# A change to a kernel

A Trainium2 kernel in raw Bass. Each change is traced through the code before it is run; then its result is given, and at the end why.

## The inputs

From the reference program:

~~~python
D_MODEL = 1024
BATCH = 1
SEQ = 1024
DEPTH = 1
DEC_BATCH = 8
DEC_SEQ = 8
PAST_LEN = 1024
PAGE_SIZE = 128
HEAD_DIM = 64
NSA_HEADS = 8
NSA_KV_HEADS = 2
NSA_GROUP = NSA_HEADS // NSA_KV_HEADS
CMP_BLOCK = 32
CMP_STRIDE = 16
CMP_HIDDEN = 2 * HEAD_DIM
SEL_BLOCK = 64
N_SELECT = 16
WINDOW = 512
FOX_HEADS = 8
N_BUCKETS = 32
MAX_DISTANCE = 128
D_FF = 2816
CONV_W = 3
PLE_DIM = 256
Q_BLOCK = 128
ALPHA = (2.0 * DEPTH) ** 0.25
BETA = (8.0 * DEPTH) ** -0.25
LN_EPS = 1e-5
NSA_Q_W = NSA_HEADS * HEAD_DIM
NSA_KV_W = NSA_KV_HEADS * HEAD_DIM
NSA_GATE_W = NSA_HEADS * 3
FOX_W = FOX_HEADS * HEAD_DIM
IN_SPLITS = (NSA_Q_W, 6 * NSA_KV_W, NSA_GATE_W, FOX_W, FOX_W, FOX_W, FOX_HEADS, D_MODEL, D_MODEL)
D_IN = sum(IN_SPLITS)
kernel_name = "hybrid_nsa_fox_decoder_step"
~~~

The reference program's inputs, by name, type and shape:

~~~text
x_prompt: float32 [1, 1024, 1024]
x_sample: float32 [8, 8, 1024]
p_prompt: float32 [1, 1, 1024, 256]
p_sample: float32 [1, 8, 8, 256]
cache_fox_kv: float32 [1, 80, 128, 2, 8, 64]
cache_fox_logf: float32 [1, 80, 128, 8]
cache_nsa_kv: float32 [1, 80, 128, 4, 2, 64]
state_nsa_win: float32 [1, 8, 512, 2, 2, 64]
state_ffn_conv: float32 [1, 8, 2, 2816]
page_table: int32 [8, 8]
w_in: float32 [1, 1024, 4896]
b_forget: float32 [1, 8]
nsa_cmp_pe: float32 [1, 2, 32, 64]
nsa_cmp_w1: float32 [1, 2, 32, 64, 128]
nsa_cmp_w2: float32 [1, 2, 128, 64]
rel_bias: float32 [32, 8]
w_branch_a: float32 [1, 512, 1024]
w_branch_b: float32 [1, 512, 1024]
w_out: float32 [1, 1024, 1024]
ln1_g: float32 [1, 1024]
ln1_b: float32 [1, 1024]
ln2_g: float32 [1, 1024]
ln2_b: float32 [1, 1024]
w_ffn_up: float32 [1, 1024, 2816]
w_ffn_gate: float32 [1, 1024, 2816]
ffn_conv_w: float32 [1, 3, 2816]
ffn_conv_b: float32 [1, 2816]
w_ffn_down: float32 [1, 2816, 1024]
w_ple: float32 [1, 256, 1024]
w_ple_gate: float32 [1, 1024, 1024]
~~~

## The kernel

This version passes the check below. Parts that the changes do not touch are left out, as marked.

~~~python
from contextlib import ExitStack
import concourse.bass as bass
from concourse import mybir
F32 = mybir.dt.float32
I32 = mybir.dt.int32
ALU = mybir.AluOpType
ACT = mybir.ActivationFunctionType
P = 128
D = 1024
KD = D // P
T = 1024
NREQ, TQ = 8, 8
# ... lines 13 to 17 left out
RP = NT * P
NTP = T // P
HD = 64
# ... lines 21 to 23 left out
WINDOW = 512
# ... lines 25 to 28 left out
ALPHA = 2.0 ** 0.25
# ... lines 30 to 32 left out
FLOOR = 1.0e29
# ... lines 34 to 38 left out
NDIST = 1160
# ... lines 40 to 42 left out
CMP, SLC, WIN, FOX = 0, 1, 2, 3
def split(w, n=512):
    return [(s, min(n, w - s)) for s in range(0, w, n)]
class Core:
    def __init__(self, nc, dram, ctx):
        self.nc, self.dram, self.ctx, self.live = nc, dram, ctx, []
        self.ps = ctx.enter_context(nc.psum_tensor("ps", [P, 8, 512], F32))
        self.bank = self.ps[:].rearrange("p b n -> p (b n)")
# ... lines 51 to 58 left out
        return self.nc.dram_tensor(name, shape, F32, kind="Internal").ap()
def view(arena, a, *shape, rows=P):
    n = 1
    for w in shape:
        n *= w
    flat = arena[0:rows, a:a + n]
    if len(shape) == 1:
        return flat
    names = " ".join("abcde"[:len(shape)])
    return flat.rearrange(f"p ({names}) -> p {names}", **{"abcde"[j]: w for j, w in enumerate(shape[:-1])})
class EarlyLayout:
    def __init__(self, arena):
        self.w_rows = view(arena, 0, KD, W_N)
        self.fk = view(arena, 24064, FW)
        self.x_rows = view(arena, 25600, 2, D)
        self.kv4, self.win_gate = view(arena, 31744, 2, 512), view(arena, 32768, 2, 288)
        self.onehot, self.rev = view(arena, 0, 2 * NDIST, rows=33), view(arena, 2320, 2 * NDIST, rows=8)
        self.w1, self.w2, self.pe = view(arena, 4640, 2, 16, P), view(arena, 8736, 2, HD), view(arena, 8864, 2, 16)
        self.rawT, self.hid, self.raw = view(arena, 8896, 4, 8, 64), view(arena, 10944, 2, 2, CMP_N), view(arena, 11196, 4, 4, 2, HD)
        self.neg_c = view(arena, 13244, T, rows=8)
        self.table, self.bf, self.one = view(arena, 15616, 8, rows=33), view(arena, 15624, 8), view(arena, 15632, 1)
        self.logfT = view(arena, 25600, RP, rows=8)
        self.gate_steps = [view(arena, 26752 + NT * 8 * j, NT, 8) for j in range(6)]
        self.pe_sums = view(arena, 27184, 2, P)
        self.logf_pages, self.past = view(arena, 24576, NPAGE, NREQ * 8), view(arena, 32256, PAST + NREQ * TQ, rows=NREQ * 8)
        self.ff = view(arena, 33344, NT, 8)
        self.bias_slc = view(arena, 0, 2, 2, T)
        self.bias_fox, self.diag_fox, self.causal = view(arena, 4224, 2, 2, T), view(arena, 8320, 2, 4, P), view(arena, 9344, P)
# ... lines 87 to 93 stand in the diff
    place = keep.qfT if kind == FOX else keep.qT
    return place[:, g, 0:KD * P].rearrange("p (k n) -> p k n", k=KD)
def query_weights(eng, keep, io, g):
    w_in = io["w_in"][0].rearrange("(k p) f -> p k f", p=P)
    for kvh in range(NKVH):
        c = C_NQ + kvh * NG * HD + g * HD
        eng.dma_start(query_place(keep, SLC, g)[:, :, kvh * HD:(kvh + 1) * HD], w_in[:, :, c:c + HD]).then_inc(keep.wn_in[g], 16)
    eng.dma_start(query_place(keep, FOX, g), w_in[:, :, C_FQ + g * P:C_FQ + (g + 1) * P]).then_inc(keep.wf_in[g], 16)
def slc_bias(eng, at, io, turn, there):
    for j in range(2):
        for half in range(2):
            eng.dma_start(at.bias_slc[:, half, j, :], bias_tile(io, half * NG + 2 * turn + j, False, P - T, P, T)).then_inc(there[j], 16)
PIECES = ((0, 512), (512, 800), (800, 1312), (1312, W_N))
def turn_blocks(nc, out, rows):
    m, n = rows.shape[0], rows.shape[1] // P
    for q in range(4):
        for z in range(m // 32):
            ins = nc.vector.transpose(out[q * 32:(q + 1) * 32, :, z * 32:(z + 1) * 32],
                                      rows[z * 32:(z + 1) * 32, :].rearrange("p (c w) -> p c w", c=n)[:, :, q * 32:(q + 1) * 32])
    return ins
def project_rows(k, keep, io):
    nc, ps, bank = k.nc, k.ps, k.bank
    at = keep.early
    w_rows, x_rows, kv4, win_gate, fk = at.w_rows, at.x_rows, at.kv4, at.win_gate, at.fk
    keep.wn_in, keep.wf_in = k.sems(*(f"wn{g}_in" for g in range(NG))), k.sems(*(f"wf{g}_in" for g in range(NG)))
# ... lines 119 to 127 left out
    keep.stored, keep.fk_stored = stored, fk_stored
    keep.rows_staged, keep.rows_multiplied, keep.pool_copied = (kv4_staged, win_staged, fk_staged, fv_staged), fv_ready, pool_copied
    ids_in, keep.pages_in = k.sems("ids_in", "logf_pages_in")
    cache_pages = io["cache_fox_logf"].shape[1]
    pages = [(b, p) for b in range(NREQ) for p in range(NPAGE)]
    tiles = [(i * P, min(P, R - i * P)) for i in range(NT)]
    def rows_sync(sp):
# ... lines 135 to 142 left out
        sp.dma_start(keep.ident[:], io["c_ident"]).then_inc(const_in, 16)
# ... lines 144 to 152 left out
        for i, (t0, m) in enumerate(tiles):
# ... lines 154 to 167 left out
            sp.dma_start(io["o_fox_kv"][rows, FW:2 * FW], keep.fv[0:m, i, :] if i < NTP else keep.v_new[0:m, 0:FW]).then_inc(stored[i % 2], 16)
# ... lines 169 to 202 left out
        for i, (t0, m) in enumerate(tiles):
# ... lines 204 to 221 left out
    def rows_scalar(act):
        act.wait_ge(x_turned, 1)
        nc.scalar.copy(keep.xT[:, 0:4, 0:P], ps[:, 6, :].rearrange("p (c n) -> p c n", c=4)).then_inc(first_a, 1)
        for i, (t0, m) in enumerate(tiles):
# ... lines 226 to 231 left out
            nc.scalar.copy(kv4[0:m, i % 2, :], ps[0:m, b, :]).then_inc(kv4_staged, 1)
            act.wait_ge(win_ready, i + 1)
            nc.scalar.copy(win_gate[0:m, i % 2, :], ps[0:m, b + 1, 0:288]).then_inc(win_staged, 1)
    def rows_vector(dve):
        dve.wait_ge(x_turned, 2)
        nc.vector.tensor_copy(keep.xT[:, 4:8, 0:P], ps[:, 7, :].rearrange("p (c n) -> p c n", c=4)).then_inc(first_b, 1)
        for i, (t0, m) in enumerate(tiles):
# ... lines 239 to 253 left out
            keys = keep.keyT[:, :, t0:t0 + m] if i < NTP else keep.newT[:, 4:6, :]
# ... lines 255 to 262 left out
        for i, (t0, m) in enumerate(tiles):
# ... lines 264 to 271 left out
    row = io["bias_rows"][h if isinstance(h, int) else bass.ds(h, 1)]
# ... lines 273 to 281 left out
        mm = pe.matmul(out[:, kv:kv + 1], cw.pe_sums[:, kv, :], cw.one, start=True, stop=True)
# ... lines 283 to 294 left out
        mm = pe.matmul(out[0:CMP_N, HD + h * HD:HD + (h + 1) * HD], cw.hid[:, 1, h, :], cw.w2[:, 1, :], start=True, stop=True)
    return mm
def prepare_prompt(k, keep, io, rows):
    nc, ps, bank = k.nc, k.ps, k.bank
    rows_sync, rows_tensor, rows_scalar, rows_vector, rows_gpsimd = rows
    LOW, HIGH = 0, 7
    with ExitStack() as local:
# ... lines 302 to 306 left out
        keep.slc_in = k.sems("slc0_bias_in", "slc1_bias_in")
# ... lines 308 to 319 left out
        pieces = split(2 * NDIST, 464)
# ... lines 321 to 435 left out
        def _(act):
            rows_scalar(act)
            def save(g):
                act.wait_ge(nsa_ready, g + 1)
                nc.scalar.activation(keep.qT[:, g, 0:726].rearrange("p (b n) -> p b n", b=2), ps[:, 4:6, 0:363], ACT.Copy, scale=SCALE)
                nc.scalar.activation(keep.qT[:, g, 726:R], ps[:, 6, 0:R - 726], ACT.Copy, scale=SCALE).then_inc(nsa_saved, 1)
            act.wait_ge(z_done, 3)
            nc.scalar.activation(e[:], neg_abs[:], ACT.Exp).then_inc(act_done, 1)
            act.wait_ge(act_done, 1)
            nc.scalar.activation(ln[:], e[:], ACT.Ln, bias=1.0).then_inc(act_done, 1)
            nc.scalar.activation(keep.gates[:], keep.gates[:], ACT.Sigmoid).then_inc(act_done, 1)
            for n, (s, w_) in enumerate(pieces):
                act.wait_ge(table_ready, n + 1)
                nc.scalar.copy(rev[:, s:s + w_], ps[0:8, (LOW, HIGH)[n % 2], 0:w_]).then_inc(rev_done, 1)
            act.wait_ge(rev_done, len(pieces))
# ... lines 451 to 455 left out
            for s in range(0, NT, 4):
                m = min(4, NT - s)
                act.wait_ge(logf_turned, s // 4 + 1)
                nc.scalar.copy(logfT[:, s * P:(s + m) * P], ps[0:8, (HIGH, LOW)[s // 4 % 2], 0:m * P]).then_inc(logfT_done, 1)
            save(1)
            for c in (0, 2):
                act.wait_ge(raw_turned, c + 1)
                nc.scalar.copy(cw.rawT[:, c], ps[:, HIGH, :].rearrange("p (m f) -> p f m", f=8)).then_inc(rawT_a, 1)
            save(2)
            act.wait_ge(pages_turned, 1)
            nc.scalar.copy(past[:, 0:512], ps[0:NREQ * 8, LOW, :]).then_inc(past_a, 1)
            act.wait_ge(hid_ready, 1)
            act.wait_ge(pb_saved, 1)
            for kv in range(2):
                nc.scalar.activation(cw.hid[:, kv].rearrange("p h n -> p (h n)"),
                                     ps[:, HIGH, kv * 2 * CMP_N:(kv + 1) * 2 * CMP_N], ACT.Gelu_apprx_tanh,
                                     bias=keep.cmp_bias[:, kv:kv + 1]).then_inc(hid_saved, 1)
            save(3)
        @block.vector
        def _(dve):
            rows_vector(dve)
            n = [0]
            def step(ins):
                n[0] += 1
                ins.then_inc(dve_step, 1)
                dve.wait_ge(dve_step, n[0])
            def save(g):
                dve.wait_ge(fox_ready, g + 1)
                nc.vector.tensor_scalar(keep.qfT[:, g, 0:726].rearrange("p (b n) -> p b n", b=2), ps[:, 1:3, 0:363], SCALE, None, ALU.mult)
                nc.vector.tensor_scalar(keep.qfT[:, g, 726:R], ps[:, 3, 0:R - 726], SCALE, None, ALU.mult).then_inc(fox_saved, 1)
            dve.wait_ge(bias_in, 48)
            dve.wait_ge(keep.pool_copied, 4 * NT)
            nc.vector.tensor_tensor(z[:], keep.ff[:], bf[:].rearrange("p (o h) -> p o h", o=1).broadcast_to([P, NT, 8]),
                                    ALU.add).then_inc(z_done, 1)
            dve.wait_ge(z_done, 1)
            nc.vector.tensor_scalar(neg_abs[:], z[:], -1.0, None, ALU.mult).then_inc(z_done, 1)
# ... lines 492 to 507 left out
            for l in range(16):
                for kv in range(2):
# ... lines 510 to 514 left out
                    else:
                        nc.vector.scalar_tensor_tensor(out=acc, in0=row, scalar=weight, in1=acc, op0=ALU.mult,
                                                       op1=ALU.add).then_inc(pe_weighted, 1)
# ... lines 518 to 529 left out
            nc.vector.tensor_tensor_scan(past[:, 0:PAST + TQ], one[0:NREQ * 8].broadcast_to([NREQ * 8, PAST + TQ]), past[:, 0:PAST + TQ], 0.0,
                                         ALU.mult, ALU.subtract).then_inc(past_set, 1)
            dve.wait_ge(past_set, 1)
            nc.vector.tensor_copy(past[:, PAST + TQ:].rearrange("p (b t) -> p b t", t=TQ),
                                  past[:, PAST:PAST + TQ].rearrange("p (o t) -> p o t", o=1).broadcast_to([NREQ * 8, NREQ - 1, TQ])).then_inc(past_set, 1)
# ... lines 535 to 576 stand in the diff
        at = keep.early
        bias_slc, bias_win, bias_fox, diag_fox, causal = at.bias_slc, at.bias_win, at.bias_fox, at.diag_fox, at.causal
        probs, probs_cmp, nmax, sums = at.probs, at.probs_cmp, at.nmax, at.sums
        spare = keep.xT[:].rearrange("p c n -> p (c n)")
        probsT = spare[:, 0:8 * T].rearrange("p (b t h j q) -> p b t h j q", b=2, t=NTP, h=2, j=2)
        probsT_cmp = spare[:, 8 * T:9 * T].rearrange("p (b t h j q) -> p b t h j q", b=2, t=1, h=2, j=2)
        (mask_in, win_in, fox_in, scores_ready, half_max, logits_done, exp_done, guarded, inverse_ready,
         diag_ready, normed, turned_a, turned_b, saved_a, saved_b, pv_done, nsa_saved, fox_saved) = k.sems(
            "mask_in", "win_bias_in", "fox_bias_in", "scores_ready", "half_max", "logits_done",
            "exp_done", "sum_guarded", "inverse_ready", "diag_ready", "normed", "pa_turned_a", "pa_turned_b",
            "pa_saved_a", "pa_saved_b", "pv_done", "pa_nsa_saved", "pa_fox_saved")
        slc_in = keep.slc_in
        queries_ready, queries_a, queries_b = k.sems("fox3_ready", "fox3_saved_a", "fox3_saved_b")
        query_banks = TURN_BANKS
        keep.cw_in, = k.sems("cw_in_r")
        keep.k_in = k.sems(*(f"k_pages{s}_in" for s in range(4)))
        ahead = RequestLayout(keep, keep.arena)
# ... lines 594 to 622 stand in the diff
                        sp.dma_start(bias_fox[:, half, j, :], bass.AP(row.tensor, row.offset, [[0, P], [1, T]])).then_inc(fox_in, 16)
                if turn == 0:
                    sp.dma_start(io["o_win_sample"][:, 0:WINDOW - TQ, :],
                                 io["state_nsa_win"][0].rearrange("b t k h d -> b t (k h d)")[:, TQ:WINDOW, :]).then_inc(win_copied, 16)
                    sp.dma_start(io["o_win_sample"][:, WINDOW - TQ:WINDOW, :],
                                 io["o_win_rows"][T:R, :].rearrange("(b t) c -> b t c", t=TQ)).then_inc(win_copied, 16)
# ... lines 629 to 640 left out
            sp.dma_start(ahead.overlap[0:CMP_N, :], io["c_overlap"]).then_inc(keep.const_in, 16)
            for r in range(2):
                half = slice(r * 64, (r + 1) * 64)
                sp.dma_start(ahead.same[half, half], io["c_same"]).then_inc(keep.const_in, 16)
                sp.dma_start(ahead.block_no[half, :], io["c_block"]).then_inc(keep.const_in, 16)
# ... lines 646 to 679 stand in the diff
                for half, turned, saved in ((0, turned_a, saved_b), (1, turned_b, saved_a)):
                    if c == 0:
# ... lines 682 to 694 stand in the diff
                pe.wait_ge(saved_b, TURNED_BEFORE[p.n + 1])
                turned = turned_of(p)
                done = p.done
# ... lines 698 to 704 stand in the diff
                                mm = pe.matmul(ps[half * HD:(half + 1) * HD, 6, 256 + j * P:256 + (j + 1) * P],
# ... lines 706 to 726 stand in the diff
                    mm = pe.matmul(ps[:, query_banks[b], 0:n], query_place(keep, FOX, NG - 1)[:, c, :], keep.xT[:, c, t0:t0 + n],
# ... lines 728 to 788 stand in the diff
            def save(p, c):
# ... lines 790 to 832 stand in the diff
                if p.branch == WIN:
# ... lines 834 to 865 stand in the diff
            nc.gpsimd.memset(ahead.q_nsa, 0.0).then_inc(zero_set, 1)
            nc.gpsimd.memset(ahead.same, 0.0).then_inc(zero_set, 1)
            nc.gpsimd.memset(ahead.fox_new, NEG).then_inc(zero_set, 1)
            pool.wait_ge(zero_set, 3)
# ... lines 870 to 886 stand in the diff
TILES = [(i * P, min(P, R - i * P)) for i in range(NT)]
LAST = NT - 1
PASSES = [list(range(s, min(s + OUT_GROUP, NT))) for s in range(0, NT, OUT_GROUP)]
RING = 6
LOADS = [(n, c) for n in range(len(PASSES)) for c in range(NFF)]
# ... lines 892 to 894 left out
def block_of(blocks, t):
    return next(b for b, (t0, n) in enumerate(blocks) if t0 <= t < t0 + n)
class Layout:
    def __init__(self, keep, arena):
        early = [keep.qT[:].rearrange("p g r -> p (g r)"), keep.qfT[:].rearrange("p g r -> p (g r)")]
        def at(a, *shape):
# ... lines 901 to 903 left out
            flat = arena[:, a:a + n]
# ... lines 905 to 924 left out
        self.sig, self.part = at(31232, 2, 2, 363), at(32684, 2, 363)
# ... lines 926 to 946 left out
ARENA = 33416
# ... lines 948 to 987 left out
class Ring:
    BANKS = (0, 1, 2)
    def __init__(self):
        self.order = list(ring_entries())
        self.index = {(n, name): e for e, (n, name, _) in enumerate(self.order)}
        self.engine = [e for _, _, e in self.order]
        self.done = [sum(1 for x in self.engine[:i + 1] if x == self.engine[i]) for i in range(len(self.order))]
    def bank(self, n, name):
        return self.BANKS[self.index[n, name] % 3]
class RequestLayout:
    def __init__(self, keep, arena):
        xT = keep.xT[:].rearrange("p c n -> p (c n)")
        def cut(flat):
            spot = [0]
            def at(*shape, to=None):
# ... lines 1003 to 1007 left out
                part = flat[:, spot[0]:spot[0] + n]
# ... lines 1009 to 1023 left out
        self.bias_slc, self.slc_new = at(PAST + TQ), at(P)
        self.bias_win, self.win_new = at(WINDOW + TQ), at(P)
# ... lines 1026 to 1028 left out
        self.nmax, self.part, self.sums, self.coef = at(4), at(6), at(4), at(4)
# ... lines 1030 to 1074 left out
def request_attention(k, keep, io, arena, x_back, m_there):
    nc, ps, bank = k.nc, k.ps, k.bank
# ... lines 1077 to 1099 left out
    with nc.Block() as block:
        @block.sync
        def _(sp):
# ... lines 1103 to 1108 left out
            def keys(n, p):
# ... lines 1110 to 1163 left out
            for half in range(2):
                sp.wait_ge(fox_pv, 2 * N_ - 1 + half)
                part = slice(half * 4 * RP, (half + 1) * 4 * RP)
# ... lines 1167 to 1215 left out
        def _(pe):
# ... lines 1217 to 1227 left out
            def turn(b, col, rows, src):
                kk = src.shape[0]
                return pe.transpose(ps[0:rows, b, col:col + kk], src, keep.ident[0:kk, 0:kk])
            def keys(n, p):
# ... lines 1232 to 1456 left out
        def _(act):
# ... lines 1458 to 1462 left out
            def exps(probs, w, j, done):
                nc.scalar.activation(probs[:, 0:w], probs[:, 0:w], ACT.Exp, bias=at.nmax[:, j:j + 1], scale=-1.0,
                                     accum_out=at.sums[:, j:j + 1]).then_inc(done, 1)
            def tiles(b, m):
                return ps[:, b, 0:m * P].rearrange("p (t q) -> p t q", t=m)
            def raw_rows(n, kv, par):
                name = f"raw{kv}{par}a"
                act.wait_ge(ring_filled, ring.index[n, name] + 1)
                for h in range(2):
                    ins = nc.scalar.copy((at.rawT_v if kv else at.rawT_k)[par * HD:(par + 1) * HD, h],
                                         ps[h * HD:(h + 1) * HD, ring.bank(n, name), :].rearrange("p (m f) -> p f m", f=8))
                ins.then_inc(ring_act, 1)
            def gelu(n, kv):
                e = ring.index[n, f"hidden{kv}"]
                act.wait_ge(ring_filled, e + 1)
                nc.scalar.activation(at.hid[:, kv, :], ps[:, ring.bank(n, f"hidden{kv}"), 0:4 * CMP_N], ACT.Gelu_apprx_tanh,
                                     bias=keep.cmp_bias[:, kv:kv + 1]).then_inc(ring_act, 1)
# ... lines 1480 to 1518 left out
        def _(dve):
# ... lines 1520 to 1524 left out
            def logits(dst, scores, bias, low, init, done):
                nc.vector.tensor_tensor_reduce(dst, scores, bias, -1.0, init, ALU.add, ALU.min, low).then_inc(done, 1)
            def raw_rows(n, kv, par):
                name = f"raw{kv}{par}b"
                dve.wait_ge(ring_filled, ring.index[n, name] + 1)
                for h in range(2):
                    ins = nc.vector.tensor_copy((at.rawT_v if kv else at.rawT_k)[par * HD:(par + 1) * HD, 2 + h],
# ... lines 1532 to 1547 left out
            def forget_turned(n):
                dve.wait_ge(ring_filled, ring.index[n, "out_fox"] + 1)
                b = ring.bank(n, "out_fox")
                for r in range(2):
                    for h in range(2):
                        rows = slice(h * HD, (h + 1) * HD)
                        columns = bank[rows, b * 512:b * 512 + 4 * 144].rearrange("p (c x) -> p c x", x=144)
                        ins = nc.vector.tensor_copy(keep.qfT[rows, :, T + 16 * n + 8 * r:T + 16 * n + 8 * r + 8],
                                                    columns[:, :, r * 64 + 8 * h:r * 64 + 8 * h + 8])
                ins.then_inc(ring_dve, 1)
            for n in range(N_ + 1):
# ... lines 1559 to 1632 left out
                if late:
                    dve.wait_ge(ring_filled, ring.index[m, "out_nsa"] + 1)
                    src = ps[:, ring.bank(m, "out_nsa"), 0:P].rearrange("p (r k g t) -> p k g r t", r=2, k=2, t=TQ)
                    for h in range(2):
                        rows = slice(h * HD, (h + 1) * HD)
                        ins = nc.vector.tensor_copy(keep.qT[rows, :, T + 16 * m:T + 16 * n].rearrange("p g (r t) -> p g r t", r=2), src[rows, h])
# ... lines 1639 to 1670 left out
def trunk(k, keep, io, arena, x_back, m_there):
    nc, ps, bank = k.nc, k.ps, k.bank
    x = keep.xT
    with ExitStack() as local:
# ... lines 1675 to 1710 left out
        def _(sp):
# ... lines 1712 to 1720 left out
            def gated_weights(c2, e):
                n = (2 * c2 + e) * P
                cols = slice(n, n + P) if isinstance(c2, int) else bass.ds(n, P)
# ... lines 1724 to 1737 left out
            def down_weights(n):
                p, c = LOADS[n]
                if n >= RING:
                    before, last = LOADS[n - RING]
# ... lines 1742 to 1772 left out
        def _(pe):
            def turn(i, src):
                t0, m = TILES[i]
                pe.wait_ge(normed2, i + 1)
                for h in range(2):
                    if i > 6:
                        pe.wait_ge(saved2, 2 * (i - 1) + h + 1)
                    for j in range(4):
                        c = 4 * h + j
                        ins = pe.transpose(ps[:, 6 + h, j * P:j * P + m], src[0:m, c * P:(c + 1) * P], keep.ident[0:m, 0:m])
# ... lines 1783 to 1801 left out
            for i, (t0, m) in enumerate(TILES):
# ... lines 1803 to 1805 left out
                for c in range(KD):
# ... lines 1807 to 1812 left out
                    for n in range(2):
                        if i >= 3 and c == (m < P):
                            pe.wait_ge(evacuated1, 2 * (i - 3) + n + 1)
                        cols = slice(n * 512, (n + 1) * 512)
# ... lines 1817 to 2218 left out
        keep = Keep()
# ... lines 2220 to 2229 left out
        keep.ident = sb(ctx, "ident", [P, P])
        keep.gates = sb(ctx, "gates", [P, NT, 24])
        keep.xT = sb(ctx, "xT", [P, KD, RP])
        keep.qT = sb(ctx, "qT", [P, NG, R])
        keep.qfT = sb(ctx, "qfT", [P, 4, R])
        keep.newT = sb(ctx, "newT", [P, 6, NREQ * TQ])
        keep.v_new = sb(ctx, "v_new", [64, FW + 2 * P])
        keep.gates_r = sb(ctx, "gates_r", [P, NREQ // 2, 3])
        keep.cmp_bias = sb(ctx, "cmp_bias", [P, 2])
        keep.page_ids = ctx.enter_context(nc.sbuf_tensor("page_ids", [1, NREQ * NPAGE], I32))
        arena = keep.arena = sb(ctx, "arena", [P, ARENA])
        at = keep.early = EarlyLayout(arena)
        keep.fkT, keep.keyT, keep.v_slc, keep.v_win, keep.fv, keep.ff = at.fkT, at.keyT, at.v_slc, at.v_win, at.fv, at.ff
        keep.kcT, keep.vc = at.kcT, at.vc
        rows = project_rows(k, keep, io)
# ... lines 2245 to 2261 left out
        row = np.where(masked, 32, bucket(dist))
        onehot[row, w, np.arange(NDIST)] = 1.0
    ident = np.eye(P, dtype=np.float32)
    q = np.arange(P)
    causal = np.where(q[None, :] > q[:, None], np.float32(NEG), np.float32(0)).astype(np.float32)
    row = np.arange(64)
# ... lines 2268 to 2295 left out
    for name, shape in _OUTS:
# ... lines 2297 to 2309 left out
~~~

## The check

Each version is built for the chip and then run in the instruction-level simulator with its race detector on. The run must end, and the outputs must be finite and agree with the reference within bounds. A version can fail by a data race, a semaphore race, a deadlock, NaN or inf, wrong values, a read of memory that it has not written, or a refusal by the build. The simulator fills memory that was never written with NaN and refuses most reads of bytes that still belong to an earlier tile.

## Change 1, to the kernel above

~~~diff
--- before.py
+++ after.py
@@ -87,7 +87,7 @@
         self.probs, self.probs_cmp = view(arena, 9472, 3, 2, T), view(arena, 15616, 2, 2, 64)
         self.fkT, self.fv = view(arena, 15872, 4, T), view(arena, 19968, NTP, FW)
         self.kcT, self.vc = view(arena, 24064, 64), view(arena, 24128, P, rows=64)
-        self.nmax, self.sums = view(arena, 24256, 4, 2, 2), view(arena, 24272, 4, 2)
+        self.nmax, self.sums = view(arena, 24256, 4, 2, 2, 2), view(arena, 24288, 4, 2, 2)
         self.bias_win = view(arena, 25088, 2, 2, WINDOW + P)
         self.keyT, self.v_slc, self.v_win = view(arena, 27648, 2, T), view(arena, 29696, NTP, P), view(arena, 30720, NTP, P)
 def query_place(keep, kind, g):
@@ -535,42 +535,56 @@
             dve.wait_ge(kcvc_ready, 1)
             nc.vector.tensor_copy(keep.kcT[:, 0:CMP_N], ps[:, HIGH, 0:CMP_N]).then_inc(kcvc_saved, 1)
             nc.vector.tensor_copy(keep.vc[0:CMP_N, :], ps[0:CMP_N, HIGH, HD:HD + P]).then_inc(kcvc_saved, 1)
-class Pair:
-    def __init__(self, n, turn, i, branch, j):
-        self.n, self.turn, self.i, self.branch, self.j = n, turn, i, branch, j
-        self.g = 2 * turn + j
+class Unit:
+    def __init__(self, n, turn, i, branch, heads, bigs):
+        self.n, self.turn, self.i, self.branch, self.heads = n, turn, i, branch, heads
+        self.both, self.first, self.last = len(heads) == 2, heads[0] == 0, heads[-1] == 1
         done = self.done = turn * NTP + TILE_ORDER.index(i)
-        self.group = 4 * done + GROUPS.index(branch)
+        self.group = group_no(done, branch)
         if branch == CMP:
             self.k0, self.width = 0, 8 * i + 7
-            self.slot, self.buf, self.freed = j, done % 2, self.group - 8 + 1
+            self.buf, self.freed = done % 2, group_no(done - 2, CMP) + 1
         else:
             big = BIG.index(branch)
             self.k0, self.width = 0, (i + 1) * P
             if branch == WIN:
                 self.k0 = max(0, i - WINDOW // P) * P
                 self.width = (i + 1) * P - self.k0
-            self.slot = (6 * done + 2 * big + j) % 3
+            self.slot = bigs % 3
             self.buf = (3 * done + big) % 2
-            before = GROUPS.index(BIG[big - 2]) + 4 * (done - (big < 2))
-            self.freed = before + 1
+            self.freed = group_no(done - (big < 2), BIG[big - 2]) + 1
         self.tiles = [(self.k0 // P + t, s, w) for t, (s, w) in enumerate(split(self.width, P))]
-        self.wide = self.width > 512
-        self.chunks = split(len(self.tiles), 4)
+        self.wide = self.width > (256 if self.both else 512)
+        self.chunks = split(len(self.tiles), 2 if self.both else 4)
 TILE_ORDER = (6, 0, 5, 1, 4, 2, 3, 7)
 FIRST_TILE, LAST_TILE = TILE_ORDER[0], TILE_ORDER[-1]
-ORDER = ((CMP, 0), (SLC, 0), (SLC, 1), (WIN, 0), (CMP, 1), (WIN, 1), (FOX, 0), (FOX, 1))
-GROUPS, BIG = (SLC, CMP, WIN, FOX), (SLC, WIN, FOX)
-PAIRS = [Pair((t * NTP + y) * 8 + x, t, i, br, j)
-         for t in range(2) for y, i in enumerate(TILE_ORDER) for x, (br, j) in enumerate(ORDER)]
-NPAIR, AHEAD, VALUES_BEHIND = len(PAIRS), 3, 2
-TURNED_BEFORE = [sum(len(q.chunks) for q in PAIRS[:n]) for n in range(NPAIR + 1)]
-FOX_SPLITS = [sum(q.branch == FOX and q.i > 0 for q in PAIRS[:n]) for n in range(NPAIR + 1)]
+SINGLE = ((CMP, (0,)), (SLC, (0,)), (SLC, (1,)), (WIN, (0,)), (CMP, (1,)), (WIN, (1,)), (FOX, (0,)), (FOX, (1,)))
+DOUBLE = ((CMP, (0, 1)), (SLC, (0, 1)), (WIN, (0, 1)), (FOX, (0, 1)))
+BIG = (SLC, WIN, FOX)
+def groups_of(i):
+    return (CMP, SLC, WIN, FOX) if i < 4 else (SLC, CMP, WIN, FOX)
+def group_no(done, branch):
+    return 4 * done + groups_of(TILE_ORDER[done % NTP]).index(branch)
+def units_in_order():
+    units, bigs = [], 0
+    for t in range(2):
+        for i in TILE_ORDER:
+            for branch, heads in (DOUBLE if i < 4 else SINGLE):
+                units.append(Unit(len(units), t, i, branch, heads, bigs))
+                bigs += branch != CMP
+    return units
+UNITS_P = units_in_order()
+NUNIT, AHEAD = len(UNITS_P), 3
+TURNED_BEFORE = [sum(len(q.chunks) for q in UNITS_P[:n]) for n in range(NUNIT + 1)]
+FOX_SPLITS = [sum(2 * len(q.heads) for q in UNITS_P[:n] if q.branch == FOX and q.i > 0) for n in range(NUNIT + 1)]
+WHOLE_BEHIND, HALVES_BEHIND = {CMP: (2,), SLC: (1,), WIN: (1,), FOX: (1,)}, (1, 2)
+def values_behind(p):
+    return WHOLE_BEHIND[p.branch] if p.both else HALVES_BEHIND
 TURN_BANKS = (4, 5, 7)
 def turn_bank(p, c, half):
     return TURN_BANKS[(2 * (TURNED_BEFORE[p.n] + c) + half) % 3]
-def pair_no(turn, i, branch, j):
-    return (turn * NTP + TILE_ORDER.index(i)) * 8 + ORDER.index((branch, j))
+def unit_no(turn, i, branch, j):
+    return next(q.n for q in UNITS_P if (q.turn, q.i, q.branch) == (turn, i, branch) and j in q.heads)
 def prompt_attention(k, keep, io):
     nc, ps, bank = k.nc, k.ps, k.bank
     with ExitStack() as local:
@@ -594,29 +608,38 @@
         win_copied, zero_set = k.sems("win_copied", "zero_set")
         (keep.raw_in, keep.neg_c_in, keep.const_in, keep.filled_in, keep.queries_ready, keep.neg_c_ready) = k.sems(
             "raw_in_r", "neg_c_in", "const_in_r", "filled_in", "queries_ready", "neg_c_ready")
-        def scores_at(p, half, s=0, w=None):
-            base = half * 1024 + (0 if p.wide else (p.n % 2) * 512)
+        def scores_at(p, half, j, s=0, w=None):
+            base = half * 1024 + (0 if p.wide else (p.n % 2) * 512) + (j * (512 if p.wide else 256) if p.both else 0)
             return bank[:, base + s:base + s + (p.width if w is None else w)]
-        def probs_of(p, half, s=0, w=None):
-            return (probs_cmp if p.branch == CMP else probs)[:, p.slot, half, s:s + (p.width if w is None else w)]
+        def probs_of(p, half, j, s=0, w=None):
+            w = p.width if w is None else w
+            if p.branch == CMP:
+                return probs_cmp[:, j, half, s:s + w]
+            s += 512 * j if p.both else 0
+            return probs[:, p.slot, half, s:s + w]
         def turned_of(p):
             return (probsT_cmp if p.branch == CMP else probsT)[:, p.buf]
+        def turned_rows(p, t0, m, w, half):
+            heads = slice(p.heads[0], p.heads[-1] + 1)
+            return turned_of(p)[0:w, t0:t0 + m, half, heads, :].rearrange("p t j q -> p t (j q)")
+        def turned_bank(p, c, m, w, half):
+            return ps[0:w, turn_bank(p, c, half), 0:m * len(p.heads) * P].rearrange("p (t x) -> p t x", t=m)
         block = local.enter_context(nc.Block())
         @block.sync
         def _(sp):
             sp.dma_start(causal[:], io["c_causal"]).then_inc(mask_in, 16)
             for turn in range(2):
                 if turn:
-                    sp.wait_ge(logits_done, 2 * pair_no(0, LAST_TILE, CMP, 1) + 2)
+                    sp.wait_ge(logits_done, 2 * unit_no(0, LAST_TILE, CMP, 1) + 2)
                     slc_bias(sp, at, io, turn, slc_in)
                 if turn:
-                    sp.wait_ge(logits_done, 2 * pair_no(0, LAST_TILE, WIN, 1) + 2)
+                    sp.wait_ge(logits_done, 2 * unit_no(0, LAST_TILE, WIN, 1) + 2)
                 for half in range(2):
                     for j in range(2):
                         sp.dma_start(bias_win[:, half, j, :],
                                      bias_tile(io, half * NG + 2 * turn + j, True, -WINDOW, P, WINDOW + P)).then_inc(win_in, 16)
                 if turn:
-                    sp.wait_ge(logits_done, 2 * pair_no(0, LAST_TILE, FOX, 1) + 2)
+                    sp.wait_ge(logits_done, 2 * unit_no(0, LAST_TILE, FOX, 1) + 2)
                 for half in range(2):
                     for j in range(2):
                         row = io["neg_sums"][4 * turn + 2 * j + half:4 * turn + 2 * j + half + 1, :]
@@ -646,34 +669,35 @@
                 sp.dma_start(ahead.fox_new[half, 56 + 8 * r:64 + 8 * r], io["c_newmask"]).then_inc(keep.filled_in, 16)
             sp.wait_ge(win_copied, 16 * 26)
             sp.dma_start(ahead.neg_c, io["neg_rows"][0:P, :]).then_inc(keep.neg_c_in, 16)
-            sp.wait_ge(logits_done, 2 * pair_no(1, LAST_TILE, CMP, 1) + 2)
+            sp.wait_ge(logits_done, 2 * unit_no(1, LAST_TILE, CMP, 1) + 2)
             compressor_weights(sp, ahead, io, keep.cw_in)
-            sp.wait_ge(logits_done, 2 * pair_no(1, LAST_TILE, WIN, 1) + 2)
+            sp.wait_ge(logits_done, 2 * unit_no(1, LAST_TILE, WIN, 1) + 2)
             for p in range(4):
                 key_pages(sp, ahead, io, keep.first_ids, 0, p, keep.k_in)
-            sp.wait_ge(logits_done, 2 * NPAIR)
+            sp.wait_ge(logits_done, 2 * NUNIT)
             for p in range(NPAGE):
                 raw_page(sp, ahead, io, keep.first_ids, 0, 0, p, keep.raw_in)
         @block.tensor
         def _(pe):
             def scores(p):
-                wait_for = p.n if p.wide or (p.n and PAIRS[p.n - 1].wide) else p.n - 1
+                wait_for = p.n if p.wide or (p.n and UNITS_P[p.n - 1].wide) else p.n - 1
                 if wait_for > 0:
                     pe.wait_ge(logits_done, 2 * wait_for)
-                pieces = split(p.width)
-                for s, w in pieces:
+                pieces = [(j, s, w) for j in p.heads for s, w in split(p.width)]
+                for j, s, w in pieces:
+                    g = 2 * p.turn + j
                     cols = slice(p.k0 + s, p.k0 + s + w)
                     for half in range(2):
                         rows = slice(half * HD, (half + 1) * HD)
-                        q = (keep.qfT if p.branch == FOX else keep.qT)[rows, p.g, p.i * P:(p.i + 1) * P]
+                        q = (keep.qfT if p.branch == FOX else keep.qT)[rows, g, p.i * P:(p.i + 1) * P]
                         if p.branch == FOX:
-                            keys = keep.fkT[rows, p.g, cols]
+                            keys = keep.fkT[rows, g, cols]
                         elif p.branch == CMP:
                             keys = keep.kcT[rows, cols]
                         else:
                             keys = keep.keyT[rows, 0 if p.branch == SLC else 1, cols]
-                        mm = pe.matmul(scores_at(p, half, s, w), q, keys, start=True, stop=True)
-                        if s + w == p.width:
+                        mm = pe.matmul(scores_at(p, half, j, s, w), q, keys, start=True, stop=True)
+                        if (j, s, w) == pieces[-1]:
                             mm.then_inc(scores_ready, 1)
             def turn(p, c):
                 t0, m = p.chunks[c]
@@ -682,13 +706,14 @@
                         pe.wait_ge(normed, 2 * p.n + half + 1)
                     if TURNED_BEFORE[p.n] + c + half >= 2:
                         pe.wait_ge(saved, TURNED_BEFORE[p.n] + c + half - 1)
-                    for x, (kt, s, w) in enumerate(p.tiles[t0:t0 + m]):
-                        mm = pe.transpose(ps[0:w, turn_bank(p, c, half), x * P:(x + 1) * P], probs_of(p, half, s, w), keep.ident[:])
+                    for x, ((kt, s, w), j) in enumerate((tile, j) for tile in p.tiles[t0:t0 + m] for j in p.heads):
+                        mm = pe.transpose(ps[0:w, turn_bank(p, c, half), x * P:(x + 1) * P], probs_of(p, half, j, s, w), keep.ident[:])
                     mm.then_inc(turned, 1)
             def weighted_values(p, part):
                 last = len(p.tiles) - 1
-                cut = (last + 2) // 2
+                cut = last + 1 if p.both else (last + 2) // 2
                 some = list(enumerate(p.tiles))[part * cut:(part + 1) * cut]
+                heads = (0, 1) if p.both else (part,)
                 if p.branch != FOX and not some:
                     return
                 pe.wait_ge(saved_a, TURNED_BEFORE[p.n + 1])
@@ -698,7 +723,7 @@
                 if p.branch == FOX:
                     if part == 0:
                         pe.wait_ge(nsa_saved, done + 1)
-                    for j in (part,):
+                    for j in heads:
                         for x, (kt, s, w) in enumerate(p.tiles):
                             for half in range(2):
                                 h = 2 * (2 * p.turn + j) + half
@@ -706,21 +731,22 @@
                                                keep.fv[:, kt, h * HD:(h + 1) * HD], turned[:, x, half, j, :],
                                                start=(x == 0), stop=(x == last))
                 else:
-                    if p.branch == SLC and part == 0 and done:
+                    opens = p.branch == groups_of(p.i)[0]
+                    if opens and part == 0 and done:
                         pe.wait_ge(fox_saved, done)
                     for x, (kt, s, w) in some:
                         for half in range(2):
                             v = keep.vc[0:w, :] if p.branch == CMP else (keep.v_slc if p.branch == SLC else keep.v_win)[:, kt, :]
                             mm = pe.matmul(ps[half * HD:(half + 1) * HD, 6, 0:256], v[:, half * HD:(half + 1) * HD],
                                            turned[0:w, x, half].rearrange("p j q -> p (j q)"),
-                                           start=(p.branch == SLC and x == 0), stop=(p.branch == WIN and x == last))
-                if part == 1 if p.branch == FOX else some[-1][0] == last:
+                                           start=(opens and x == 0), stop=(p.branch == WIN and x == last))
+                if heads[-1] == 1 if p.branch == FOX else some[-1][0] == last:
                     mm.then_inc(pv_done, 1)
             def values_beside(n):
-                for part in (1, 0):
-                    q = n - 1 - part
-                    if 0 <= q < NPAIR and PAIRS[q].j == 1:
-                        weighted_values(PAIRS[q], part)
+                for behind in (2, 1):
+                    q = UNITS_P[n - behind] if 0 <= n - behind < NUNIT else None
+                    if q and q.last and behind in values_behind(q):
+                        weighted_values(q, values_behind(q).index(behind))
             def last_queries(b):
                 t0, n = BLOCKS[b]
                 for c in range(KD):
@@ -728,61 +754,62 @@
                                    start=(c == 0), stop=(c == KD - 1))
                 mm.then_inc(queries_ready, 1)
             pe.wait_ge(keep.wf_in[NG - 1], 16)
-            scores(PAIRS[0])
-            scores(PAIRS[1])
+            scores(UNITS_P[0])
+            scores(UNITS_P[1])
             last_queries(0)
-            scores(PAIRS[2])
+            scores(UNITS_P[2])
             last_queries(1)
             last_queries(2)
             pe.wait_ge(queries_a, 1)
             pe.wait_ge(queries_b, 1)
-            for p in PAIRS:
+            for p in UNITS_P:
                 if p.n == 1:
                     pe.wait_ge(queries_a, 2)
                 turn(p, 0)
-                if p.n + AHEAD < NPAIR:
-                    scores(PAIRS[p.n + AHEAD])
+                if p.n + AHEAD < NUNIT:
+                    scores(UNITS_P[p.n + AHEAD])
                 values_beside(p.n)
                 if len(p.chunks) > 1:
                     turn(p, 1)
-            values_beside(NPAIR)
-            values_beside(NPAIR + 1)
+            values_beside(NUNIT)
+            values_beside(NUNIT + 1)
         @block.vector
         def _(dve):
             def logits(p):
                 if p.i == FIRST_TILE:
                     if p.branch in (SLC, CMP):
-                        dve.wait_ge(slc_in[p.j], 32 * p.turn + 32)
-                    elif p.j == 0:
+                        for j in p.heads:
+                            dve.wait_ge(slc_in[j], 32 * p.turn + 32)
+                    elif p.first:
                         dve.wait_ge(win_in if p.branch == WIN else fox_in, 64 * p.turn + 64)
-                if p.j == 0 and p.branch == FOX:
+                if p.first and p.branch == FOX:
                     dve.wait_ge(diag_ready, p.done + 1)
                 for half in range(2):
                     dve.wait_ge(scores_ready, 2 * p.n + half + 1)
-                    dst = probs_of(p, half)
-                    low = nmax[:, p.n % 4, half, 0:1]
-                    if p.branch == FOX:
-                        first = p.width - P
-                        part = nmax[:, p.n % 4, half, 1:2]
-                        if first:
-                            nc.vector.tensor_tensor_reduce(dst[:, 0:first], scores_at(p, half, 0, first), bias_fox[:, half, p.j, 0:first],
-                                                           -1.0, FLOOR, ALU.add, ALU.min, part).then_inc(half_max, 1)
-                            dve.wait_ge(half_max, 2 * FOX_SPLITS[p.n] + half + 1)
-                        nc.vector.tensor_tensor_reduce(dst[:, first:], scores_at(p, half, first, P), diag_fox[:, p.done % 2, 2 * half + p.j, :],
-                                                       -1.0, part if first else FLOOR, ALU.add, ALU.min, low).then_inc(logits_done, 1)
-                        continue
-                    if p.branch == SLC:
-                        bias = bias_slc[:, half, p.j, T - p.width:T]
-                    elif p.branch == WIN:
-                        bias = bias_win[:, half, p.j, WINDOW + P - p.width:WINDOW + P]
-                    else:
-                        first = T - P + 31 - p.i * P
-                        bias = bias_slc[:, half, p.j, first:first + 16 * (p.width - 1) + 1:16]
-                    nc.vector.tensor_tensor_reduce(dst, scores_at(p, half), bias, -1.0, FLOOR, ALU.add, ALU.min,
-                                                   low).then_inc(logits_done, 1)
+                    for x, j in enumerate(p.heads):
+                        dst = probs_of(p, half, j)
+                        low, part = nmax[:, p.n % 4, half, x, 0:1], nmax[:, p.n % 4, half, x, 1:2]
+                        if p.branch == FOX:
+                            first = p.width - P
+                            if first:
+                                nc.vector.tensor_tensor_reduce(dst[:, 0:first], scores_at(p, half, j, 0, first), bias_fox[:, half, j, 0:first],
+                                                               -1.0, FLOOR, ALU.add, ALU.min, part).then_inc(half_max, 1)
+                                dve.wait_ge(half_max, FOX_SPLITS[p.n] + len(p.heads) * half + x + 1)
+                            ins = nc.vector.tensor_tensor_reduce(dst[:, first:], scores_at(p, half, j, first, P), diag_fox[:, p.done % 2, 2 * half + j, :],
+                                                                 -1.0, part if first else FLOOR, ALU.add, ALU.min, low)
+                        else:
+                            if p.branch == SLC:
+                                bias = bias_slc[:, half, j, T - p.width:T]
+                            elif p.branch == WIN:
+                                bias = bias_win[:, half, j, WINDOW + P - p.width:WINDOW + P]
+                            else:
+                                first = T - P + 31 - p.i * P
+                                bias = bias_slc[:, half, j, first:first + 16 * (p.width - 1) + 1:16]
+                            ins = nc.vector.tensor_tensor_reduce(dst, scores_at(p, half, j), bias, -1.0, FLOOR, ALU.add, ALU.min, low)
+                    ins.then_inc(logits_done, 1)
             def invert(p):
                 dve.wait_ge(exp_done, 2 * p.n + 2)
-                s = sums[:, p.n % 4, :]
+                s = sums[:, p.n % 4, :, 0:len(p.heads)]
                 nc.vector.tensor_scalar(s, s, TINY, None, ALU.max).then_inc(guarded, 1)
                 dve.wait_ge(guarded, p.n + 1)
                 nc.vector.reciprocal(s, s).then_inc(inverse_ready, 1)
@@ -790,43 +817,43 @@
                 t0, m = p.chunks[c]
                 w = p.tiles[t0][2]
                 dve.wait_ge(turned_b, TURNED_BEFORE[p.n] + c + 1)
-                if c == 0 and p.j == 0 and p.freed > 0:
+                if c == 0 and p.first and p.freed > 0:
                     dve.wait_ge(pv_done, p.freed)
-                nc.vector.tensor_copy(turned_of(p)[0:w, t0:t0 + m, 1, p.j, :],
-                                      ps[0:w, turn_bank(p, c, 1), 0:m * P].rearrange("p (t q) -> p t q", t=m)).then_inc(saved_b, 1)
+                nc.vector.tensor_copy(turned_rows(p, t0, m, w, 1), turned_bank(p, c, m, w, 1)).then_inc(saved_b, 1)
             def save_queries(b):
                 t0, n = BLOCKS[b]
                 dve.wait_ge(queries_ready, 3)
                 nc.vector.tensor_scalar(keep.qfT[:, NG - 1, t0:t0 + n], ps[:, query_banks[b], 0:n], SCALE, None, ALU.mult).then_inc(queries_a, 1)
-            for p in PAIRS[0:AHEAD]:
+            for p in UNITS_P[0:AHEAD]:
                 logits(p)
-            invert(PAIRS[0])
-            invert(PAIRS[1])
+            invert(UNITS_P[0])
+            invert(UNITS_P[1])
             save_queries(0)
             save_queries(2)
-            for p in PAIRS:
+            for p in UNITS_P:
                 save(p, 0)
-                if p.n + AHEAD < NPAIR:
-                    logits(PAIRS[p.n + AHEAD])
+                if p.n + AHEAD < NUNIT:
+                    logits(UNITS_P[p.n + AHEAD])
                 if len(p.chunks) > 1:
                     save(p, 1)
-                if p.n + AHEAD - 1 < NPAIR:
-                    invert(PAIRS[p.n + AHEAD - 1])
+                if p.n + AHEAD - 1 < NUNIT:
+                    invert(UNITS_P[p.n + AHEAD - 1])
         @block.scalar
         def _(act):
             def exps(p, half):
                 act.wait_ge(logits_done, 2 * p.n + half + 1)
-                x = probs_of(p, half)
-                nc.scalar.activation(x, x, ACT.Exp, bias=nmax[:, p.n % 4, half, 0:1], scale=-1.0,
-                                     accum_out=sums[:, p.n % 4, half:half + 1]).then_inc(exp_done, 1)
+                for n, j in enumerate(p.heads):
+                    x = probs_of(p, half, j)
+                    ins = nc.scalar.activation(x, x, ACT.Exp, bias=nmax[:, p.n % 4, half, n, 0:1], scale=-1.0,
+                                               accum_out=sums[:, p.n % 4, half, n:n + 1])
+                ins.then_inc(exp_done, 1)
             def save(p, c):
                 t0, m = p.chunks[c]
                 w = p.tiles[t0][2]
                 act.wait_ge(turned_a, TURNED_BEFORE[p.n] + c + 1)
-                if c == 0 and p.j == 0 and p.freed > 0:
+                if c == 0 and p.first and p.freed > 0:
                     act.wait_ge(pv_done, p.freed)
-                nc.scalar.copy(turned_of(p)[0:w, t0:t0 + m, 0, p.j, :],
-                               ps[0:w, turn_bank(p, c, 0), 0:m * P].rearrange("p (t q) -> p t q", t=m)).then_inc(saved_a, 1)
+                nc.scalar.copy(turned_rows(p, t0, m, w, 0), turned_bank(p, c, m, w, 0)).then_inc(saved_a, 1)
             def save_out(p):
                 heads, cols = slice(2 * p.turn, 2 * p.turn + 2), slice(p.i * P, (p.i + 1) * P)
                 act.wait_ge(pv_done, p.group + 1)
@@ -834,32 +861,33 @@
                     nc.scalar.copy(keep.qT[:, heads, cols], ps[:, 6, 0:256].rearrange("p (j q) -> p j q", j=2)).then_inc(nsa_saved, 1)
                 elif p.branch == FOX:
                     nc.scalar.copy(keep.qfT[:, heads, cols], ps[:, 6, 256:512].rearrange("p (j q) -> p j q", j=2)).then_inc(fox_saved, 1)
-            for p in PAIRS[0:AHEAD]:
+            for p in UNITS_P[0:AHEAD]:
                 exps(p, 0)
                 if p.n < AHEAD - 1:
                     exps(p, 1)
             act.wait_ge(queries_ready, 3)
             t0, n = BLOCKS[1]
             nc.scalar.activation(keep.qfT[:, NG - 1, t0:t0 + n], ps[:, query_banks[1], 0:n], ACT.Copy, scale=SCALE).then_inc(queries_b, 1)
-            for p in PAIRS:
+            for p in UNITS_P:
                 save(p, 0)
-                if p.n + AHEAD - 1 < NPAIR:
-                    exps(PAIRS[p.n + AHEAD - 1], 1)
+                if p.n + AHEAD - 1 < NUNIT:
+                    exps(UNITS_P[p.n + AHEAD - 1], 1)
                 if len(p.chunks) > 1:
                     save(p, 1)
-                if p.n + AHEAD < NPAIR:
-                    exps(PAIRS[p.n + AHEAD], 0)
-                q = PAIRS[p.n - VALUES_BEHIND] if p.n >= VALUES_BEHIND else None
-                if q and q.j == 1 and q.branch in (WIN, FOX):
-                    save_out(q)
-            save_out(PAIRS[-1])
+                if p.n + AHEAD < NUNIT:
+                    exps(UNITS_P[p.n + AHEAD], 0)
+                for behind in (2, 1):
+                    q = UNITS_P[p.n - behind] if p.n >= behind else None
+                    if q and q.last and q.branch in (WIN, FOX) and values_behind(q)[-1] == behind:
+                        save_out(q)
+            save_out(UNITS_P[-1])
         @block.gpsimd
         def _(pool):
             def set_diagonal(p):
                 if p.i == FIRST_TILE:
                     pool.wait_ge(fox_in, 64 * p.turn + 64)
                 if p.done % NTP >= 2:
-                    pool.wait_ge(logits_done, 2 * pair_no(p.turn, TILE_ORDER[p.done % NTP - 2], FOX, 1) + 2)
+                    pool.wait_ge(logits_done, 2 * unit_no(p.turn, TILE_ORDER[p.done % NTP - 2], FOX, 1) + 2)
                 nc.gpsimd.tensor_tensor(diag_fox[:, p.done % 2], bias_fox[:, :, :, p.i * P:(p.i + 1) * P].rearrange("p h j n -> p (h j) n"),
                                         causal[:].rearrange("p (o n) -> p o n", o=1).broadcast_to([P, 4, P]),
                                         ALU.add).then_inc(diag_ready, 1)
@@ -870,17 +898,20 @@
             nsa_queries(nc, keep, ahead, 0, keep.queries_ready)
             pool.wait_ge(keep.queries_ready, 4)
             pool.wait_ge(mask_in, 16)
-            for p in PAIRS:
-                if p.branch == WIN and p.j == 0:
+            for p in UNITS_P:
+                if p.branch == WIN and p.first:
                     set_diagonal(p)
                 pool.wait_ge(inverse_ready, p.n + 1)
                 for half in range(2):
-                    x = probs_of(p, half)
-                    gate = 1.0 if p.branch == FOX else keep.gates[:, p.i, half * 12 + p.g * 3 + p.branch:half * 12 + p.g * 3 + p.branch + 1]
-                    nc.gpsimd.tensor_scalar(x, x, sums[:, p.n % 4, half:half + 1], gate, ALU.mult, ALU.mult).then_inc(normed, 1)
+                    for n, j in enumerate(p.heads):
+                        x = probs_of(p, half, j)
+                        column = half * 12 + (2 * p.turn + j) * 3 + p.branch
+                        gate = 1.0 if p.branch == FOX else keep.gates[:, p.i, column:column + 1]
+                        ins = nc.gpsimd.tensor_scalar(x, x, sums[:, p.n % 4, half, n:n + 1], gate, ALU.mult, ALU.mult)
+                    ins.then_inc(normed, 1)
             pool.wait_ge(keep.filled_in, 32)
             pool.wait_ge(keep.neg_c_in, 16)
-            pool.wait_ge(normed, 2 * NPAIR)
+            pool.wait_ge(normed, 2 * NUNIT)
             nc.gpsimd.tensor_tensor(ahead.neg_c[:, PAST:PAST + 64], ahead.neg_c[:, PAST:PAST + 64], ahead.fox_new[:, 56:120],
                                     ALU.add).then_inc(keep.neg_c_ready, 1)
 OUT_GROUP = 3
~~~

### Trace

1. Hunks in order.
- Layout: `nmax` becomes 4×2×2×2 at 24256; `sums` 4×2×2 at 24288.
- `Pair` becomes `Unit`: tiles i<4 run both heads in one unit; `group`, `slot`, `freed`, `wide`, `chunks`, `FOX_SPLITS`, `values_behind` change.
- `scores_at`/`probs_of` gain `j` offsets; `turned_rows`, `turned_bank` are new.
- Sync waits are renamed to `unit_no`.
- PE: `scores` and `turn` loop over heads; `weighted_values` gains `opens`; `values_beside` changes; the main loop still calls only `turn(p, 0)` and `turn(p, 1)`.
- DVE, ACT, Pool: head loops with one increment per half; `save_out` timing follows `values_behind`.

2. Space. `nmax` covers 24256..24288, `sums` 24288..24304. `vc` ends at 24128+128=24256 and `bias_win` starts at 25088, so they are disjoint. `fk` (24064) and `logf_pages` (24576) belong to earlier phases; the growth is 24 words.

3. Unit list. TILE_ORDER (6,0,5,1,4,2,3,7) gives per turn: tile 6 n=0..7, tile 0 8..11, tile 5 12..19, tile 1 20..23, tile 4 24..31, tile 2 32..35, tile 3 36..39, tile 7 40..47. NUNIT=96.

4. Do chunks exceed the two that are turned? Double units have at most 4 tiles (i=3, width 512; WIN has k0=0), and `split(4, 2)` gives 2. Single units: 8 tiles, `split(8, 4)` gives 2. Each transpose group is m×heads ≤ 4 blocks of 128, one bank. The x order is (tile, j), matching `"p t (j q)"` and `t=m` in `turned_bank`. In probsT, j and q are adjacent, so the merge is legal. CMP double: one tile, w≤31, 256 columns.

5. Score banks. Double wide (i=2,3): base half×1024 + j×512, width ≤512, banks 0..3. Double narrow: half×1024 + (n%2)×512 + j×256, width ≤256, one bank. Two `start=True` matmuls in a bank are harmless as each also stops. Halves land in banks differing by 2. `wait_for` is n for wide or after-wide, else n−1, freeing the bank of n−2. Case n−2 wide, n−1 narrow: the wait `2*(n-1)` covers n−2. `scores_ready` increments twice per unit, on the last piece; the Trainium skill, "TensorE: Matmul & The Clock Gate", states matmuls finish in program order. The half-0 increment follows j=0 half 1 as well, and DVE half 0 reads banks that the last half-1 matmul does not write.

6. One increment after two heads. `logits_done` rides on the j=1 instruction; ACT then reads j=0 `probs` and `nmax` from the earlier DVE instruction. The Trainium skill, "PSUM — Partial Sum Buffer", calls the ScalarE/VectorE/GpSimdE queues strict FIFO; it does not state completion order. The passing code relies on the same pattern (`raw_rows`, `save(g)`), and for Pool each core handles its own 16 partitions in order, so the completion of the second instruction on all cores follows the first. A residual risk remains. `half_max`: old count `2*FOX_SPLITS+half+1`; new `FOX_SPLITS` counts 2×heads, and in unit order (half, x) the value is heads×half+x+1. For tile 6: units 6, 7 give 1,2 then 3,4; tile 0 adds none; consistent.

7. `probs` slot reuse. `slot = bigs % 3`. Logits(n+3) is issued after DVE `save(n, 0)`, which waited `turned_b` for chunk 0 of n. Is the prior slot user finished? In double tiles SLC, WIN, FOX, CMP, SLC: the same slot returns after 4 units. In single tiles the distance can be 3: WIN1(5), FOX0, FOX1, then CMP(8), SLC(9): bigs WIN1=3, SLC(9)=6, distance 4. Tile 0 WIN(10): bigs 7, FOX0(6) bigs 4, distance 4. FOX(11): FOX1(7), 4. Distance 3 would need three consecutive bigs ahead: WIN1(5), FOX0, FOX1, next is CMP; SLC(9), WIN, FOX, next CMP0(12). SLC0(1), SLC1, WIN0, CMP1(4), WIN1(5): 4. Always ≥4, so unit n−1's last save precedes logits(n+3) on DVE, and `turned_b` of its last chunk follows all its transposes. `probs_cmp[:, j]`: CMP1(4) to CMP(8) is 4; CMP(8) to CMP0(12) is 4; CMP(32) to CMP(36) is 4. Closed.

8. `pv_done` order against `groups_of`. Single tile at base b: SLC1(b+2) parts at b+3, b+4; CMP1(b+4) part 0 at b+5; WIN1(b+5) at b+6, b+7; FOX1(b+7) at b+8, b+9: order SLC, CMP, WIN, FOX. Next tile double at c=b+8: CMP(c) at c+2 (behind 2 first), SLC(c+1) at c+2, WIN at c+3, FOX at c+4. Order CMP, SLC, WIN, FOX, after the prior FOX at c+1. Double after double: FOX at c+4, CMP at c+6. Single after double: SLC1 at +3. Counts match. At n=c+2 values run before `turn(c+2, 1)`; SLC(c+1) saves come from turns of iteration c+1.

9. Is `freed` reachable? CMP: `group_no(done-2, CMP)+1`; done=0: `-2 % 8`=6, tile 3, −8+0+1<0, skipped. done=1: −4+1+1<0. SLC: `BIG[-2]`=WIN of done−1; WIN: FOX of done−1; FOX: SLC of done. Double WIN(c+2) save needs FOX(c−1) done at c or c+1: fine. Double FOX(c+3) needs SLC at c+2: fine. Double SLC(c+1) needs previous WIN, long done.

10. `save_out` and bank 6. Double WIN(c+2): ACT at end of iteration c+3 waits `pv_done`, given at PE iteration c+3, needing saves of unit c+2 (done in ACT iteration c+2). PE FOX at c+4 waits `nsa_saved`: met. ACT iteration c+3 before that: save(c+3,1) needs `turn(c+3,1)`, after values at c+3, not blocked. FOX(c+3) `save_out` at end of ACT iteration c+4; the opener waits `fox_saved` at c+6 or later. Single FOX1(c−1): values at c, c+1; `save_out` at the end of ACT iteration c+1; CMP opener at PE iteration c+2 waits `fox_saved ≥ done`. ACT iteration c+1 needs turns of c+1, `exps(c+3,1)` and `exps(c+4,0)`: logits(c+4) in DVE iteration c+1, scores(c+4) in PE iteration c+1. All before PE c+2, so no cycle. `fox_saved` follows `nsa_saved` copy ordering through the FOX wait, so the opener's overwrite of 0:256 is ordered.

11. Written-bits. The opener's `start` clears the bank on its quadrants; CMP writes all 64 rows×256 columns per half; SLC, WIN accumulate. FOX double: j outer, so j=0 finishes its group before j=1 starts. `vc[0:w]` and `turned[0:w]` cover written rows.

12. Query overwrite. `save_out` writes `qT` of tile i after all scores of that tile: WIN values follow CMP, SLC, WIN scores. `qfT` likewise. Tail: unit 95 is single FOX1; loop reaches behind 2 only to 93 (WIN1); `save_out(UNITS_P[-1])` covers FOX. `set_diagonal` at Pool unit c+2 serves logits(c+3), issued in DVE iteration c. Pool reaches unit c+2 after waiting `inverse_ready ≥ c+2` for unit c+1; invert(c+1) is at the end of DVE iteration c−1. Reachable. PE `turn(c,0)` is unaffected; invert(c+2) follows logits(c+3) and Pool waits for it only after the diagonal. Its own wait, FOX of done−2, is long met. `nmax`/`sums` slot n%4: logits(n+4) in DVE iteration n+1, after `normed` of n.

13. Weighing. No certain fault is found. The riskiest new access is the CMP opener into bank 6, closed by `pe.wait_ge(fox_saved, done)` under `opens`; next is the single increment behind two heads. The version is forecast to pass.

Verdict before the run: it passes the check (chance of passing: 77 in 100).

### Result

The version passed the check.

## Why change 1 passed

A near version failed with a data race:

~~~text
RaceCondition: Single-core race (core 0)
WRITE(arena) without proper synchronization with prior op READ(arena) which is PE instruction #663, but this WRITE is only synchronized with PE instructions through #659.
Prior Instruction I-3138 :  PE Matmult wait:S[pa_saved_b]>=8 out=[dt.float32@ps_set+2048:[[4096, 128], [1, 128]]] in=[dt.float32@ident_set:[[128, 128], [1, 128]], dt.float32@arena_set+9984:[[33416, 128], [1, 128]]] start_tensor_calc=True stop_tensor_calc=True is_transpose=True tile_size=(128, 128) tile_position=(0, 0)  update:S[pa_turned_a]++1
[cut]
~~~

From that version to this one:

~~~diff
--- before.py
+++ after.py
@@ -541,8 +541,8 @@
         self.both, self.first, self.last = len(heads) == 2, heads[0] == 0, heads[-1] == 1
         done = self.done = turn * NTP + TILE_ORDER.index(i)
-        self.group = 4 * done + GROUPS.index(branch)
+        self.group = group_no(done, branch)
         if branch == CMP:
             self.k0, self.width = 0, 8 * i + 7
-            self.slot, self.buf, self.freed = 0, done % 2, self.group - 8 + 1
+            self.buf, self.freed = done % 2, group_no(done - 2, CMP) + 1
         else:
             big = BIG.index(branch)
@@ -553,6 +553,5 @@
             self.slot = bigs % 3
             self.buf = (3 * done + big) % 2
-            before = GROUPS.index(BIG[big - 2]) + 4 * (done - (big < 2))
-            self.freed = before + 1
+            self.freed = group_no(done - (big < 2), BIG[big - 2]) + 1
         self.tiles = [(self.k0 // P + t, s, w) for t, (s, w) in enumerate(split(self.width, P))]
         self.wide = self.width > (256 if self.both else 512)
@@ -561,6 +560,10 @@
 FIRST_TILE, LAST_TILE = TILE_ORDER[0], TILE_ORDER[-1]
 SINGLE = ((CMP, (0,)), (SLC, (0,)), (SLC, (1,)), (WIN, (0,)), (CMP, (1,)), (WIN, (1,)), (FOX, (0,)), (FOX, (1,)))
-DOUBLE = ((SLC, (0, 1)), (CMP, (0, 1)), (WIN, (0, 1)), (FOX, (0, 1)))
-GROUPS, BIG = (SLC, CMP, WIN, FOX), (SLC, WIN, FOX)
+DOUBLE = ((CMP, (0, 1)), (SLC, (0, 1)), (WIN, (0, 1)), (FOX, (0, 1)))
+BIG = (SLC, WIN, FOX)
+def groups_of(i):
+    return (CMP, SLC, WIN, FOX) if i < 4 else (SLC, CMP, WIN, FOX)
+def group_no(done, branch):
+    return 4 * done + groups_of(TILE_ORDER[done % NTP]).index(branch)
 def units_in_order():
     units, bigs = [], 0
@@ -575,5 +578,5 @@
 TURNED_BEFORE = [sum(len(q.chunks) for q in UNITS_P[:n]) for n in range(NUNIT + 1)]
 FOX_SPLITS = [sum(2 * len(q.heads) for q in UNITS_P[:n] if q.branch == FOX and q.i > 0) for n in range(NUNIT + 1)]
-WHOLE_BEHIND, HALVES_BEHIND = {SLC: (2,), CMP: (1,), WIN: (1,), FOX: (1,)}, (1, 2)
+WHOLE_BEHIND, HALVES_BEHIND = {CMP: (2,), SLC: (1,), WIN: (1,), FOX: (1,)}, (1, 2)
 def values_behind(p):
     return WHOLE_BEHIND[p.branch] if p.both else HALVES_BEHIND
@@ -729,5 +732,6 @@
                                                start=(x == 0), stop=(x == last))
                 else:
-                    if p.branch == SLC and part == 0 and done:
+                    opens = p.branch == groups_of(p.i)[0]
+                    if opens and part == 0 and done:
                         pe.wait_ge(fox_saved, done)
                     for x, (kt, s, w) in some:
@@ -736,5 +740,5 @@
                             mm = pe.matmul(ps[half * HD:(half + 1) * HD, 6, 0:256], v[:, half * HD:(half + 1) * HD],
                                            turned[0:w, x, half].rearrange("p j q -> p (j q)"),
-                                           start=(p.branch == SLC and x == 0), stop=(p.branch == WIN and x == last))
+                                           start=(opens and x == 0), stop=(p.branch == WIN and x == last))
                 if heads[-1] == 1 if p.branch == FOX else some[-1][0] == last:
                     mm.then_inc(pv_done, 1)
~~~

The weak place is the three-slot ring `probs`, `self.slot = bigs % 3`, with `AHEAD` = 3. The rule comes from the code: `logits(UNITS_P[p.n + AHEAD])` follows only `save(p, 0)`, whose `turned_b` wait covers chunk 0 of unit n and all chunks of earlier units. A slot may therefore return after four units, or after three only if its last user has one chunk.

`DOUBLE` beginning with `CMP`, like `SINGLE`, keeps every distance at four or more. The kernel before was protected the same way: `ORDER` began with `(CMP, 0)`.

In the near version `DOUBLE` began with `SLC`: after tile 6, WIN1 is unit 5 (bigs 3) and SLC is unit 8 (bigs 6), both in slot 0, three apart. WIN1 has five key tiles, so two chunks. The message fits: I-3138 is a PE transpose reading `arena_set+9984` = 9472+512, key tile 4 of slot 0, half 0. It waits `pa_saved_b`>=8, and `TURNED_BEFORE[5]` = 8 with c=1, half=0 gives 8. The cut message does not name the write; by the code, the next write to those words is `logits` of unit 8, whose j=1 head starts at `512 * j`; its waits, `turned_b` for chunk 0 of unit 5 and `scores_ready` for unit 8, are both met before `turn(p, 1)` of unit 5. The other hunks move `group_no`, `opens` and `WHOLE_BEHIND` to follow the new order, so that in tiles i<4 CMP opens bank 6 with `start`.

The trace in hindsight. Step 7 decided it: slot distance at least four. Its listed distances recount correctly and "Always ≥4" holds: the unlisted ones, such as SLC1(2) to FOX0(6) at 4 and, for head 1 of `probs_cmp`, CMP(8) to CMP1(16) at 8, do not fall below. Its clause "In single tiles the distance can be 3" is false for this version, as its own count shows. Step 13 named the bank 6 opener as riskiest, while the near version shows the `probs` slot reuse was. Step 6 leaned on the passing code's pattern; the run settles the single increment behind two heads for the race detector only, the chip not run. Step 2 took the phases of `fk` and `logf_pages` from left-out lines.

To carry over. When units that share a ring of slots are merged or reordered under a fixed lookahead, count the unit distance between users of each slot across tile boundaries. Compare it with the chunk that the writer's wait actually covers.
